# A change to a kernel

A Trainium2 kernel in Tile. Each change is traced through the code before it is run; then its result is given, and at the end why.

## The inputs

From the reference program:

~~~python
D_MODEL = 2048
BATCH = 1
SEQ = 512
DEPTH = 1
PLE_DIM = 256
MIX_WIDTH = D_MODEL
LRU_WIDTH = MIX_WIDTH // 2
LRU_BLOCKS = 16
LRU_BLOCK_DIM = LRU_WIDTH // LRU_BLOCKS
CONV_WIDTH = 4
LRU_C = 8.0
HEAD_DIM = 64
N_HEADS = (MIX_WIDTH - LRU_WIDTH) // HEAD_DIM
N_KV = 4
HEADS_PER_KV = N_HEADS // N_KV
KV_W = N_KV * HEAD_DIM
CMP_LEN = 32
CMP_STRIDE = 16
CMP_HIDDEN = 256
SEL_BLOCK = 64
N_SELECT = 16
N_LOCAL_FORCED = 2
WINDOW = 512
Q_BLOCK = 128
SEL_Q_CHUNK = 32
N_BUCKETS = 32
MAX_DISTANCE = 128
D_FF = 4 * D_MODEL
NORM_EPS = 1e-6
NEG_INF = -1e30
FORCE_SCORE = 1e4
IN_SIZES = (LRU_WIDTH, LRU_WIDTH, N_HEADS * HEAD_DIM, KV_W, KV_W, KV_W, KV_W, KV_W, KV_W, 3 * N_HEADS)
IN_DIM = sum(IN_SIZES)
SPLIT_POINTS = tuple(int(v) for v in np.cumsum(IN_SIZES)[:-1])
kernel_name = "hymba_rglru_nsa_hybrid_layer"
~~~

The reference program's inputs, by name, type and shape:

~~~text
x: float32 [1, 512, 2048]
p: float32 [1, 1, 512, 256]
norm_mix_pre: float32 [1, 2048]
norm_mix_post: float32 [1, 2048]
norm_mlp_pre: float32 [1, 2048]
norm_mlp_post: float32 [1, 2048]
w_in: float32 [1, 2048, 4656]
conv_w: float32 [1, 4, 1024]
conv_b: float32 [1, 1024]
lru_wa: float32 [1, 16, 64, 64]
lru_ba: float32 [1, 16, 64]
lru_wx: float32 [1, 16, 64, 64]
lru_bx: float32 [1, 16, 64]
lru_lambda: float32 [1, 1024]
cmp_pe_k: float32 [1, 32, 64]
cmp_w1_k: float32 [1, 2048, 256]
cmp_w2_k: float32 [1, 256, 64]
cmp_pe_v: float32 [1, 32, 64]
cmp_w1_v: float32 [1, 2048, 256]
cmp_w2_v: float32 [1, 256, 64]
rel_bias: float32 [32, 16]
gnorm_lru: float32 [1, 1024]
gnorm_nsa: float32 [1, 1024]
w_out: float32 [1, 2048, 2048]
mlp_w1: float32 [1, 2048, 8192]
mlp_w2: float32 [1, 8192, 2048]
ple_gate: float32 [1, 2048, 2048]
ple_proj: float32 [1, 256, 2048]
~~~

## The kernel

This version passes the check below. Parts that the changes do not touch are left out, as marked.

~~~python
import math
from contextlib import ExitStack
import numpy as np
import concourse.bass as bass
import concourse.tile as tile
from concourse import mybir
F32 = mybir.dt.float32
F32R = mybir.dt.float32r
AF = mybir.ActivationFunctionType
ALU = mybir.AluOpType
AX = mybir.AxisListType
P = 128
S = 512
D = 2048
KT = D // P
DFF = 8192
LW = 1024
NH = 16
NG = 4
R = 4
HD = 64
NB = 4
NCMP = 31
# ... lines 24 to 26 left out
FC = 8
NCHUNK = DFF // P // FC
NTAB = 1039
VW = 280
H = S // 2
PRIO = 20000
HL = 5
ORDER = (1, 2, 6, 7, 5, 4, 3)
GC1 = 0.7978845608028654 * 0.044715
GC0 = 0.7978845608028654
V_MIXPRE, V_MIXPOST, V_MLPPRE, V_MLPPOST = 0, 16, 32, 48
V_GLRU, V_GNSA, V_CW, V_CB, V_BA, V_BX, V_LAM = 64, 72, 80, 112, 120, 128, 136
V_N = 144
def f32(ap):
    return ap.bitcast(F32)
def rev(ap):
    dims = [list(d) for d in ap.ap]
    step, n = dims[-1]
    dims[-1] = [-step, n]
    return bass.AP(tensor=ap.tensor, offset=ap.offset + step * (n - 1), ap=dims)
class Build:
    def __init__(self, tc, ctx, A, out):
        self.tc, self.nc, self.ctx, self.A, self.out = tc, tc.nc, ctx, A, out
    def pool(self, name, bufs=1, side=None, space=None, ctx=None):
        kw = {}
        if side is not None:
            kw["side"] = side
        if space is not None:
            kw["space"] = space
        else:
            kw["reuse_waits"] = "tile"
        return (ctx or self.ctx).enter_context(self.tc.tile_pool(name=name, bufs=bufs, **kw))
    def split(self, hi, lo, src, gain=None):
        nc = self.nc
        if gain is None:
            nc.scalar.activation(hi, src, AF.Copy)
            nc.vector.tensor_tensor(lo, src, f32(hi), op=ALU.subtract)
        else:
            nc.scalar.activation(hi, src, AF.Copy, scale=gain)
            nc.vector.scalar_tensor_tensor(lo, src, gain, f32(hi), op0=ALU.mult, op1=ALU.subtract)
    def wload(self, src, n):
        nc = self.nc
        raw = self.wp.tile([P, 1024], F32, tag="wraw", name="wraw", bufs=3)
        hi = self.wp.tile([P, 1024], F32R, tag="whi", name="whi", bufs=self.wbufs)
        lo = self.wp.tile([P, 1024], F32R, tag="wlo", name="wlo", bufs=self.wbufs)
        nc.sync.dma_start(raw[:, :n], src)
        self.split(hi[:, :n], lo[:, :n], raw[:, :n])
        return hi, lo
    def mm3(self, ps, whi, wlo, ahi, alo, start, stop):
        mm = self.nc.tensor.matmul
        mm(ps, whi, ahi, start=start, stop=False)
        mm(ps, whi, alo, start=False, stop=False)
        mm(ps, wlo, ahi, start=False, stop=stop)
    def gemm(self, pss, srcs, acts):
        nk = len(acts)
        for h in range(0, nk, 8):
            n = min(8, nk - h)
            ws = [self.wload(s[:, h * P:(h + n) * P], n * P) for s in srcs]
            for kk in range(n):
                k = h + kk
                for ps, (hi, lo) in zip(pss, ws):
                    self.mm3(ps, hi[:, kk * P:(kk + 1) * P], lo[:, kk * P:(kk + 1) * P],
                             acts[k][0], acts[k][1], k == 0, k == nk - 1)
    def acc(self, tag="mm"):
        return self.ps.tile([P, S], F32, tag=tag, name="ps_" + tag, bufs=self.psb[tag])
    def sumsq(self, accs, src, first, tmp=None):
        nc = self.nc
        if first:
            nc.scalar.activation(accs, src, AF.Square)
        else:
            sq = self.sp.tile([P, S], F32, tag="sq", name="sq", bufs=1) if tmp is None else tmp
            nc.scalar.activation(sq, src, AF.Square)
            nc.gpsimd.tensor_tensor(accs, accs, sq, op=ALU.add)
    def rms(self, accs, n, name):
# ... lines 101 to 107 stand in the diff
        nc.scalar.activation(s, v, AF.Sqrt)
        nc.vector.reciprocal(r0, s)
        nc.vector.tensor_tensor(e, r0, r0, op=ALU.mult)
        nc.vector.tensor_tensor(e, e, v, op=ALU.mult)
        nc.vector.tensor_scalar(e, e, -0.5, 1.5, op0=ALU.mult, op1=ALU.add)
        nc.vector.tensor_tensor(r, e, r0, op=ALU.mult)
        ps2 = self.acc("t")
        for t in range(NB):
            nc.tensor.matmul(ps2[:, t * P:(t + 1) * P], r[:, t:t + 1].to_broadcast([P, P]), self.ident,
                             start=True, stop=True)
# ... lines 118 to 123 stand in the diff
        wctx, pctx = ExitStack(), ExitStack()
        self.sp = self.pool("stat", ctx=wctx)
        self.wp = self.pool("w", ctx=wctx)
        self.ps = self.pool("ps", space=bass.MemoryType.PSUM, ctx=pctx)
        self.dp = self.pool("dram", space=bass.MemoryType.DRAM)
        self.psb = {"mm": 3, "s": 2, "t": 2, "o": 1}
        self.wbufs = 3
        cp = self.cp
        self.vec = cp.tile([P, V_N], F32, name="vec")
        nc.sync.dma_start(self.vec, A["vecs"])
# ... lines 134 to 139 stand in the diff
        apool = self.pool("a", side=RIGHT, ctx=actx)
        ahi = apool.tile([P, KT, S], F32R, name="ahi")
        alo = apool.tile([P, KT, S], F32R, name="alo")
        acts = [(ahi[:, k, :], alo[:, k, :]) for k in range(KT)]
        with ExitStack() as c0:
            xp = self.pool("x", ctx=c0)
            for k in range(KT):
                xt = xp.tile([P, S], F32, tag="xt", name="xt", bufs=8)
                nc.sync.dma_start(xt, A["xT"][:, k, :])
                self.split(ahi[:, k, :], alo[:, k, :], xt, gain=self.vec[:, V_MIXPRE + k:V_MIXPRE + k + 1])
                self.sumsq(self.sacc[0], xt, k == 0)
# ... lines 151 to 157 stand in the diff
        with ExitStack() as c2:
            self.ap = self.pool("attn", ctx=c2)
            self.compress_phase(acts)
            with ExitStack() as c3:
                self.v_phase(ahi, alo, self.pool("vtmp", ctx=c3))
            self.ap = self.pool("heads", ctx=c2)
            self.kcd = self.ap.tile([P, 2, R, P], F32R, name="kcd")
            nc.vector.memset(f32(self.kcd), 0.0)
            self.vcb = self.ap.tile([P, R, P], F32R, name="vcb")
            nc.vector.memset(f32(self.vcb), 0.0)
            for g in range(NG):
                self.qk_phase(g, acts)
# ... lines 170 to 176 stand in the diff
            self.yacc = [self.yall[:, m // 8, m % 8, :] for m in range(KT)]
            ylctx = ExitStack()
            ylp = self.pool("yl", side=RIGHT, ctx=ylctx)
            yl = []
            for i in range(8):
                t = ylp.tile([P, S], F32, tag="ylt", name="ylt", bufs=2)
                nc.sync.dma_start(t, self.ylru_d[i])
                hi = ylp.tile([P, S], F32R, name=f"ylhi{i}")
                lo = ylp.tile([P, S], F32R, name=f"yllo{i}")
                self.split(hi, lo, t, gain=self.vec[:, V_GLRU + i:V_GLRU + i + 1])
                yl.append((hi, lo))
            for m in range(KT):
                ps = self.acc()
                self.gemm([ps], [A["w_out"][m][:, :LW]], yl)
                nc.vector.tensor_tensor(self.yacc[m], ps, RL, op=ALU.mult)
        with ExitStack() as c3:
            op = self.pool("o", ctx=c3)
            yo = []
            for i in range(8):
                t = op.tile([P, S], F32, tag="ot", name="ot", bufs=3)
                nc.sync.dma_start(t, self.o_d[i])
                self.sumsq(self.sacc[0], t, i == 0)
                hi = op.tile([P, S], F32R, name=f"ohi{i}")
# ... lines 200 to 206 stand in the diff
                t = op.tile([P, S], F32, tag="ot2", name="ot2", bufs=2)
                nc.vector.tensor_tensor(t, ps, RN, op=ALU.mult)
# ... lines 209 to 258 stand in the diff
        if i == 1:
            nc.gpsimd.tensor_tensor(y11, y12, y11, op=ALU.subtract)
        elif i == 2:
            nc.vector.tensor_tensor(t2, y22, y11, op=ALU.subtract)
        elif i == 3:
            nc.gpsimd.tensor_tensor(y12, y22, y12, op=ALU.subtract)
        else:
            nc.vector.tensor_tensor(y21, y21, t2, op=ALU.subtract)
    def combo_split(self, p, Y, t2, u):
        y11, y12, y21, y22 = Y[:, 0, :, :H], Y[:, 0, :, H:], Y[:, 1, :, :H], Y[:, 1, :, H:]
        src = {1: y11, 2: y21, 6: t2, 7: y12, 5: y11, 3: y22, 4: y21}[p]
        self.split(u[:, :, 0, :], u[:, :, 1, :], src)
    def ple_proj(self, cmb, wp):
        nc, A = self.nc, self.A
        pT = wp.tile([P, 2, S], F32, tag="raw", name="pT", bufs=5)
        nc.sync.dma_start(pT, A["pT"])
        u = []
        for k in range(2):
            u.append(cmb.tile([P, 2, S], F32R, tag="cmb", name="pu", bufs=24))
            self.split(u[k][:, 0], u[k][:, 1], pT[:, k])
        for mg in range(4):
            raw = wp.tile([P, 2, 4, P], F32, tag="raw", name="raw", bufs=5)
            nc.sync.dma_start(raw.rearrange("p k j n -> p (k j n)"), A["ple_proj"][mg])
            pss = [self.ps.tile([P, S], F32, tag="pr", name="pr", bufs=7) for _ in range(4)]
            for k in range(2):
                hi = wp.tile([P, 4, P], F32R, tag="shi", name="shi", bufs=HL)
                lo = wp.tile([P, 4, P], F32R, tag="slo", name="slo", bufs=HL)
                self.split(hi, lo, raw[:, k])
                for j in range(4):
                    self.mm3(pss[j], hi[:, j], lo[:, j], u[k][:, 0], u[k][:, 1], k == 0, k == 1)
            for j in range(0, 4, 2):
                t = wp.tile([P, 2, S], F32, tag="wsum", name="ppo", bufs=3)
                for i in range(2):
# ... lines 292 to 357 stand in the diff
        def snap(st, nm):
            st[nm] = T["sn"].tile([P, H], F32, tag="sn" + nm, name="sn" + nm, bufs=1)
# ... lines 360 to 366 stand in the diff
            elif p == 2:
                v.tensor_tensor(z1[:, :H], ps, st["p1"], op=ALU.add)
            elif p == 6:
                v.tensor_tensor(snap(st, "u2"), ps, st["p1"], op=ALU.add)
            elif p == 7:
                v.tensor_tensor(snap(st, "u3"), ps, st["u2"], op=ALU.add)
            elif p == 5:
                v.tensor_tensor(snap(st, "u4"), ps, st["u2"], op=ALU.add)
                v.tensor_tensor(z2[:, H:], ps, st["u3"], op=ALU.add)
            elif p == 4:
                v.tensor_tensor(z2[:, :H], ps, st["u3"], op=ALU.add)
# ... lines 378 to 383 stand in the diff
                if z is not None:
# ... lines 385 to 441 stand in the diff
            for a in range(2):
# ... lines 443 to 449 stand in the diff
            if i == 2:
# ... lines 451 to 460 stand in the diff
                offs = ((-20, (-13, -12, -12, -11, -11, -10, -10, -9, -8, -8, -7)),
                        (-6, (-3, -3, -2, -1, -1, 0, 0, 1, 2, 3, 4)))
            else:
                offs = ((-51, (-49, -48, -48, -45, -43, -41, -39, -37, -35, -33, -31)),
                        (-29, (-26, -24, -24, -20, -18, -16, -14, -5, -4, -3, -2)))
            for g2, (ol, os) in enumerate(offs):
                at(cb + ol, load_y, c, 2 * g2)
                for o, x in zip(os, (1, 2, -1, -3, -2, 6, -4, 7) + ORDER[4:]):
                    if x < 0:
                        at(cb + o, sum_b, -x)
                    else:
# ... lines 472 to 523 stand in the diff
        n = NTAB
        oh = bp.tile([NBUCK + 1, n], F32, name="oh")
        nc.gpsimd.dma_start(oh, A["onehot"])
        rb = bp.tile([NBUCK + 1, NH], F32, name="rb")
        nc.vector.memset(rb[NBUCK:NBUCK + 1, :], NEG)
        nc.gpsimd.dma_start(rb[:NBUCK, :], A["rel_bias"])
        bv = bp.tile([NH, n], F32, name="bv")
        for o in range(0, n, S):
            w = min(S, n - o)
            ps = self.acc("s")
            nc.tensor.matmul(ps[:NH, :w], rb, oh[:, o:o + w], start=True, stop=True)
            nc.scalar.activation(bv[:, o:o + w], ps[:NH, :w], AF.Copy, scale=-1.0)
        self.bv_d = self.dp.tile([NH, n], F32, name="bv_d")
        nc.gpsimd.dma_start(self.bv_d, bv)
    def bias_ap(self, h, off, step, rows):
        t = self.bv_d
        return bass.AP(tensor=t.tensor, offset=t.offset + h * NTAB + off, ap=[[step, rows], [1, S]])
    def softplus(self, pool):
        nc = self.nc
        sp = pool.tile([P, 8, 8], F32, name="spt")
        lam = self.vec[:, V_LAM:V_LAM + 8]
        al, e, d, s, s2, q, mx = (sp[:, i, :] for i in range(7))
        v = nc.vector
        v.tensor_scalar(mx, lam, -1.0, 0.0, op0=ALU.mult, op1=ALU.max)
        v.scalar_tensor_tensor(al, mx, 2.0, lam, op0=ALU.mult, op1=ALU.add)
        nc.scalar.activation(e, al, AF.Exp, scale=-1.0)
        v.tensor_scalar(d, e, 2.0, None, op0=ALU.add)
        v.reciprocal(d, d)
        v.tensor_tensor(s, e, d, op=ALU.mult)
        v.tensor_tensor(s2, s, s, op=ALU.mult)
        v.tensor_scalar(q, s2, 1.0 / 15, None, op0=ALU.mult)
        for c in (13, 11, 9, 7, 5, 3):
            v.scalar_tensor_tensor(q, q, 1.0 / c, s2, op0=ALU.add, op1=ALU.mult)
        v.scalar_tensor_tensor(q, q, 1.0, s, op0=ALU.add, op1=ALU.mult)
        v.scalar_tensor_tensor(q, q, 2.0, mx, op0=ALU.mult, op1=ALU.add)
        self.sp8 = self.cp.tile([P, 2, 8], F32, name="sp8")
        v.tensor_scalar(self.sp8[:, 0, :], q, 8.0, None, op0=ALU.mult)
        v.tensor_scalar(self.sp8[:, 1, :], q, -8.0, None, op0=ALU.mult)
    def lru_phase(self, acts):
        nc, A = self.nc, self.A
        V = self.vec
        with ExitStack() as c1:
            lp = self.pool("lru", ctx=c1)
            gw = {}
            for nm in ("lru_wa", "lru_wx"):
                hi = lp.tile([P, 1024], F32R, name=nm + "hi")
                lo = lp.tile([P, 1024], F32R, name=nm + "lo")
                raw = lp.tile([P, 1024], F32, tag="graw", name="graw", bufs=1)
                nc.sync.dma_start(raw, A[nm])
                self.split(hi, lo, raw)
                gw[nm] = (hi, lo)
            def tl(tag, bufs=2, dt=F32, w=S):
                return lp.tile([P, w], dt, tag=tag, name="l_" + tag, bufs=bufs)
            for i in range(8):
                col = lambda o: V[:, o + i:o + i + 1]
                ps = self.acc()
                self.gemm([ps], [A["w_in"][i]], acts)
                up = tl("up", w=S + 3)
                nc.vector.memset(up[:, :3], 0.0)
                nc.vector.tensor_tensor(up[:, 3:], ps, self.R1, op=ALU.mult)
                xc = tl("xc")
                cw = [V[:, V_CW + 8 * k + i:V_CW + 8 * k + i + 1] for k in range(4)]
                nc.vector.tensor_scalar(xc, up[:, 0:S], cw[0], col(V_CB), op0=ALU.mult, op1=ALU.add)
                for k in range(1, 4):
                    nc.vector.scalar_tensor_tensor(xc, up[:, k:k + S], cw[k], xc, op0=ALU.mult, op1=ALU.add)
                xh, xl = tl("xh", dt=F32R), tl("xl", dt=F32R)
                self.split(xh, xl, xc)
                r, ig = tl("r"), tl("ig")
                for nm, dst, bo in (("lru_wa", r, V_BA), ("lru_wx", ig, V_BX)):
                    pg = self.acc("s")
                    hi, lo = gw[nm]
                    self.mm3(pg, hi[:, i * P:(i + 1) * P], lo[:, i * P:(i + 1) * P], xh, xl, True, True)
                    nc.scalar.activation(dst, pg, AF.Sigmoid, bias=col(bo))
                a, th = tl("a"), tl("th")
                nc.scalar.activation(a, r, AF.Exp, scale=self.sp8[:, 1, i:i + 1])
                nc.scalar.activation(th, r, AF.Tanh, scale=self.sp8[:, 0, i:i + 1])
                nc.scalar.activation(r, a, AF.Square)
                nc.vector.scalar_tensor_tensor(th, r, 1.0, th, op0=ALU.add, op1=ALU.mult)
                nc.scalar.activation(th, th, AF.Sqrt)
# ... lines 603 to 605 left out
                nc.vector.tensor_tensor_scan(h, a, th, 0.0, op0=ALU.mult, op1=ALU.add)
                ps = self.acc()
                self.gemm([ps], [A["w_in"][8 + i]], acts)
                zg, z2 = tl("zg"), tl("z2")
                nc.vector.tensor_tensor(zg, ps, self.R1, op=ALU.mult)
                nc.scalar.activation(z2, zg, AF.Square)
                nc.gpsimd.tensor_scalar(z2, z2, GC1, GC0, op0=ALU.mult, op1=ALU.add)
                nc.gpsimd.tensor_tensor(z2, z2, zg, op=ALU.mult)
                nc.scalar.activation(z2, z2, AF.Tanh)
                nc.vector.scalar_tensor_tensor(z2, z2, 1.0, zg, op0=ALU.add, op1=ALU.mult)
                nc.vector.scalar_tensor_tensor(h, h, 0.5, z2, op0=ALU.mult, op1=ALU.mult)
                nc.sync.dma_start(self.ylru_d[i], h)
                self.sumsq(self.sacc[1], h, i == 0)
    def compress_phase(self, acts):
        nc, A, ap = self.nc, self.A, self.ap
        N = NG * NCMP
        self.vct = ap.tile([P, NG, HD], F32, name="vct")
        self.kcT = ap.tile([P, NG, NCMP], F32, name="kcT")
        with ExitStack() as c:
            kp = self.pool("cmp", ctx=c)
# ... lines 626 to 633 left out
            for kv in range(2):
                ck = kp.tile([P, NG, S], F32, tag="ck", name="ck", bufs=2)
                for j in range(2):
                    ps = self.acc()
                    self.gemm([ps], [A["w_in"][16 + 2 * kv + j]], acts)
                    for e in range(2):
                        src, rr = ps[64 * e:64 * e + 64, :], self.R1[64 * e:64 * e + 64, :]
                        g = 2 * j + e
                        nc.vector.tensor_tensor(ck[0:64, g, :], src, rr, op=ALU.mult)
                        nc.vector.tensor_tensor(ck[64:128, g, :S - 1], src[:, 1:], rr[:, 1:], op=ALU.mult)
                bh = kp.tile([P, 16, NG, NCMP], F32R, tag="bh", name="bh", bufs=1)
                bl = kp.tile([P, 16, NG, NCMP], F32R, tag="bl", name="bl", bufs=1)
                for j in range(16):
                    src = ck[:, :, 2 * j:2 * j + 16 * (NCMP - 1) + 1:16]
# ... lines 648 to 651 left out
                for q in range(4):
                    hi, lo = self.wload(A["cmp_w1_v" if kv else "cmp_w1_k"][:, q * 1024:(q + 1) * 1024], 1024)
                    for jj in range(4):
# ... lines 655 to 658 left out
                        mm = nc.tensor.matmul
# ... lines 660 to 691 left out
    def v_phase(self, ahi, alo, vp):
        nc, A, ap = self.nc, self.A, self.ap
# ... lines 694 to 698 left out
        for c in range(2):
            pss = [self.acc(t) for t in ("mm", "mm", "mm", "o")]
            k0 = 0
            while k0 < KT:
                n = min(3, KT - k0)
                hi, lo = self.wload(A["w_v"][c][:, k0 * VW:(k0 + n) * VW], n * VW)
                for kk in range(n):
                    k = k0 + kk
                    sl = slice(kk * VW, (kk + 1) * VW)
                    for t in range(NB):
                        o, mm = pss[t][:, :VW], nc.tensor.matmul
# ... lines 710 to 714 left out
            for t in range(NB):
                src = pss[t][:, :256].rearrange("p (b d) -> p b d", d=HD)
                rc = self.r1[:, t:t + 1]
                hi, lo = (self.vv[:, t, 4 * c:4 * c + 4, i * HD:(i + 1) * HD] for i in range(2))
# ... lines 719 to 730 left out
    def qk_phase(self, g, acts):
        nc, A, ap = self.nc, self.A, self.ap
# ... lines 733 to 744 left out
        ps = self.acc()
        self.gemm([ps], [A["w_in"][20 + 3 * g + 2]], acts)
        t = ap.tile([P, S], F32, tag="qt", name="kt", bufs=1)
        nc.vector.tensor_tensor(t, ps, self.R1, op=ALU.mult)
        self.KH = ap.tile([P, 2, S], F32R, tag="kh", name="kh", bufs=1)
        self.KL = ap.tile([P, 2, S], F32R, tag="kl", name="kl", bufs=1)
        for b in range(2):
            src = slice(64 * b, 64 * b + 64)
# ... lines 753 to 756 left out
    def group_attention(self, g):
        nc, A, ap = self.nc, self.A, self.ap
        mm = nc.tensor.matmul
# ... lines 760 to 769 left out
        for r in range(R):
            pr = slice(32 * r, 32 * r + 32)
# ... lines 772 to 786 left out
        nc.scalar.activation(pc, pc, AF.Exp, scale=-1.0)
# ... lines 788 to 800 left out
        for r in range(R):
# ... lines 802 to 805 left out
            st = ap.tile([P, 2, NB, 2], F32, tag="st", name="st", bufs=2)
# ... lines 807 to 825 left out
                    pt_ = ap.tile([P, n], F32, tag=f"P{qt}", name="P", bufs=3)
# ... lines 827 to 842 left out
            def evict(pt, n):
                hi = ap.tile([P, S], F32R, tag="pth", name="pth", bufs=4)
                lo = ap.tile([P, S], F32R, tag="ptl", name="ptl", bufs=4)
                self.split(hi[:, :n], lo[:, :n], pt[:, :n])
                return hi, lo
            last = None
            def pv_mm(kt, b, hl, o):
                vs = self.vv[:, kt, 2 * g + b, :]
                n = S - kt * P
                for x in hl:
                    nonlocal last
                    last = (po[:, :n], vs, x[:, o:o + n])
                    work.append(last)
            work = []
            for b in range(2):
# ... lines 858 to 865 left out
                hl = evict(pt, S)
# ... lines 867 to 873 left out
            hl = evict(pt, S)
# ... lines 875 to 901 left out
def layout(i):
    A = {}
# ... lines 904 to 912 left out
    base = 2 * LW + LW
# ... lines 914 to 927 left out
        A[n] = b.reshape(P, 1024)
    A["cmp_pe"] = np.stack([i[n][0].reshape(16, P).T for n in ("cmp_pe_k", "cmp_pe_v")], axis=1)
    for n in ("cmp_w1_k", "cmp_w1_v"):
        A[n] = i[n][0].reshape(16, P, 256).transpose(1, 0, 2).reshape(P, 16 * 256)
# ... lines 932 to 936 left out
    A["mlp_w1"] = _tiles(i["mlp_w1"][0])
    A["mlp_w2"] = np.stack([_tiles(x) for x in i["mlp_w2"][0].reshape(NCHUNK, FC * P, D)])
    A["ple_gate"] = _tiles(i["ple_gate"][0])
# ... lines 940 to 955 left out
    A = {n: np.ascontiguousarray(a) for n, a in layout({k: np.asarray(v) for k, v in inputs.items()}).items()}
# ... lines 957 to 961 left out
~~~

## The check

Each version is built for the chip and then run in the instruction-level simulator with its race detector on. The run must end, and the outputs must be finite and agree with the reference within bounds. A version can fail by a data race, a semaphore race, a deadlock, NaN or inf, wrong values, a read of memory that it has not written, or a refusal by the build. The simulator fills memory that was never written with NaN and refuses most reads of bytes that still belong to an earlier tile. Tile gives a tile its slot at its first write; tiles of one tag take their slots in the order in which the code first writes them, while other ready work may be reordered; a deadlock over slots is found when the kernel is built. The race detector takes semaphore waits and drains, with what follows from them, as order. Queue order serves between TensorE's matmuls and transposes, except in the row-tile case below; on another engine it does not order a compute instruction's write after an earlier compute instruction's read, whatever the distance. It also counts as data races, when nothing orders them, two engines on one PSUM bank and 32-partition quadrant, reads included; two matmuls from different row tiles of one tiling mode into one bank and quadrant; and two Pool instructions in which different Q7 cores both read or both write the same 16 partitions, the cores being counted from each operand's start partition. A wait on an engine's compute instruction covers its earlier compute instructions. Most reads of SBUF or PSUM bytes last written under another tensor's name are refused, padding included.

## Change 1, to the kernel above

~~~diff
--- before.py
+++ after.py
@@ -101,7 +101,9 @@
         nc = self.nc
         ps = self.acc("t")
         for t in range(NB):
-            nc.tensor.matmul(ps[:, t:t + 1], accs[:, t * P:(t + 1) * P], self.ones, start=True, stop=True)
+            for i, a in enumerate(accs):
+                nc.tensor.matmul(ps[:, t:t + 1], a[:, t * P:(t + 1) * P], self.ones,
+                                 start=i == 0, stop=i == len(accs) - 1)
         sm = self.cp.tile([P, 6, NB], F32, tag="rsm" + name, name="rsm" + name)
         v, s, r0, e, r, _ = (sm[:, i, :] for i in range(6))
         nc.vector.tensor_scalar(v, ps[:, :NB], 1.0 / n, EPS, op0=ALU.mult, op1=ALU.add)
@@ -118,6 +120,8 @@
         rb = self.cp.tile([P, S], F32, tag="rb", name="rb" + name, bufs=1)
         nc.scalar.activation(rb, ps2, AF.Copy)
         return r, rb
+    def sqrt_table(self):
+        self.nc.scalar.activation(self.scrap, self.ones, AF.Sqrt)
     def run(self):
         tc, nc, A = self.tc, self.nc, self.A
         self.cp = self.pool("const")
@@ -134,6 +138,7 @@
         self.ident = cp.tile([P, P], F32, name="ident")
         self.ones = cp.tile([P, 1], F32, name="ones")
         nc.vector.memset(self.ones, 1.0)
+        self.scrap = cp.tile([P, 1], F32, name="scrap")
         self.sacc = [self.sp.tile([P, S], F32, name=f"sacc{i}", tag="sacc", bufs=2) for i in range(2)]
         RIGHT, LEFT = "right", "left"
         actx = ExitStack()
@@ -151,7 +156,7 @@
             nc.sync.dma_start(self.ident, A["ident"])
             self.bias_tables(c0)
             self.softplus(xp)
-        self.r1, self.R1 = self.rms(self.sacc[0], D, "a")
+        self.r1, self.R1 = self.rms([self.sacc[0]], D, "a")
         self.ylru_d = self.dp.tile([8, P, S], F32, name="ylru_d")
         self.o_d = self.dp.tile([8, P, S], F32, name="o_d")
         self.lru_phase(acts)
@@ -170,7 +175,7 @@
                 if g == NG - 1:
                     actx.close()
                 self.group_attention(g)
-            RL = self.rms(self.sacc[1], LW, "l")[1]
+            RL = self.rms([self.sacc[1]], LW, "l")[1]
             yctx = ExitStack()
             yp = self.pool("y", side=RIGHT, ctx=yctx)
             self.yall = yp.tile([P, 2, KT // 2, S], F32, name="yall")
@@ -200,7 +205,7 @@
                 lo = op.tile([P, S], F32R, name=f"olo{i}")
                 self.split(hi, lo, t, gain=self.vec[:, V_GNSA + i:V_GNSA + i + 1])
                 yo.append((hi, lo))
-            RN = self.rms(self.sacc[0], LW, "n")[1]
+            RN = self.rms([self.sacc[0]], LW, "n")[1]
             for m in range(KT):
                 ps = self.acc()
                 self.gemm([ps], [A["w_out"][m][:, LW:]], yo)
@@ -209,50 +214,13 @@
                 nc.vector.tensor_tensor(self.yacc[m], self.yacc[m], t, op=ALU.add)
                 self.sumsq(self.sacc[1], self.yacc[m], m == 0)
         ylctx.close()
-        RO = self.rms(self.sacc[1], D, "o")[1]
+        RO = self.rms([self.sacc[1]], D, "o")[1]
         wctx.close()
         pctx.close()
-        h1_d = self.h1_d = self.dp.tile([KT, P, S], F32, name="h1_d")
-        self.f_d = self.dp.tile([DFF // P, P, S], F32, name="f_d")
         with ExitStack() as cm:
             self.ps = self.pool("ps2", space=bass.MemoryType.PSUM, ctx=cm)
             self.psb = {"t": 1}
-            self.mlp(cm, h1_d, RO, yctx)
-            RF = self.rms(self.msum, D, "f")[1]
-            yctx = self.ybctx
-        self.ps = self.pool("ps3", space=bass.MemoryType.PSUM)
-        self.psb = {"mm": 4, "s": 1, "t": 2, "o": 1}
-        self.wp = self.pool("w3")
-        with ExitStack() as c6:
-            gp = self.pool("g", ctx=c6)
-            ahi = gp.tile([P, KT, S], F32R, name="a3hi")
-            alo = gp.tile([P, KT, S], F32R, name="a3lo")
-            acts = [(ahi[:, k, :], alo[:, k, :]) for k in range(KT)]
-            for k in range(KT):
-                ht = gp.tile([P, S], F32, tag="ht", name="ht", bufs=4)
-                nc.sync.dma_start(ht, h1_d[k])
-                t = gp.tile([P, S], F32, tag="yt", name="yt3", bufs=2)
-                eng = nc.gpsimd if k % 2 else nc.vector
-                eng.tensor_tensor(t, self.yacc[k], RF, op=ALU.mult)
-                nc.vector.scalar_tensor_tensor(self.yacc[k], t, self.vec[:, V_MLPPOST + k:V_MLPPOST + k + 1], ht,
-                                               op0=ALU.mult, op1=ALU.add)
-                self.split(ahi[:, k, :], alo[:, k, :], self.yacc[k])
-            m = 0
-            while m < KT:
-                w = 2 if m == 0 else 1
-                pss = [self.acc() for _ in range(w)]
-                self.gemm(pss, [A["ple_gate"][m + i] for i in range(w)], acts)
-                for i, ps in enumerate(pss):
-                    sg = gp.tile([P, S], F32, tag="sg", name="sg", bufs=2)
-                    nc.scalar.activation(sg, ps, AF.Sigmoid)
-                    pp = gp.tile([P, S], F32, tag="pp", name="pp", bufs=3)
-                    nc.sync.dma_start(pp, self.pp_d[m + i])
-                    ot = gp.tile([P, S], F32, tag="fo", name="fo", bufs=3)
-                    nc.vector.tensor_tensor(ot, sg, pp, op=ALU.mult)
-                    nc.vector.tensor_tensor(ot, ot, self.yacc[m + i], op=ALU.add)
-                    nc.sync.dma_start(self.out[:, m + i, :], ot)
-                m += w
-        yctx.close()
+            self.back(cm, RO, yctx)
     def combo_sum(self, i, Y, t2):
         nc = self.nc
         y11, y12, y21, y22 = Y[:, 0, :, :H], Y[:, 0, :, H:], Y[:, 1, :, :H], Y[:, 1, :, H:]
@@ -292,66 +260,76 @@
                     nc.scalar.activation(t[:, i], pss[j + i], AF.Copy)
                 m = 4 * mg + j
                 nc.sync.dma_start(self.pp_d[m:m + 2].rearrange("a p n -> p a n"), t)
-    def mlp(self, cm, h1_d, RO, yctx):
+    def back(self, cm, RO, yctx):
         nc, A, tc = self.nc, self.A, self.tc
         v, g, act = nc.vector, nc.gpsimd, nc.scalar
+        V = self.vec
+        self.h1_d = self.dp.tile([KT, P, S], F32, name="h1_d")
+        self.f_d = self.dp.tile([DFF // P, P, S], F32, name="f_d")
         self.pp_d = self.dp.tile([KT, P, S], F32, name="pp_d")
-        self.msum = self.pool("stat2", ctx=cm).tile([P, S], F32, name="msum")
+        msum = self.pool("stat2", ctx=cm).tile([P, S], F32, name="msum")
         wp = self.pool("wm", ctx=cm)
         t2p = self.pool("t2", ctx=cm)
         cmb = self.pool("cmb", ctx=cm)
-        cA = ExitStack()
-        cmb2 = self.pool("cmb2", ctx=cA)
-        self.ybctx = ExitStack()
+        x2 = ExitStack()
+        xp = self.pool("x2", ctx=x2)
         self.ple_proj(cmb, wp)
         prio = tc.high_priority(offset=PRIO)
         prio.__enter__()
-        with ExitStack() as c5:
-            xp = self.pool("x2", ctx=c5)
-            for k in range(KT):
-                xt = xp.tile([P, S], F32, tag="xt", name="xt2", bufs=2)
-                nc.sync.dma_start(xt, A["xT"][:, k, :])
-                y = self.yall[:, k // 8, k % 8, :]
-                eng = g if k % 3 == 2 else v
-                eng.tensor_tensor(y, y, RO, op=ALU.mult)
-                v.scalar_tensor_tensor(y, y, self.vec[:, V_MIXPOST + k:V_MIXPOST + k + 1], xt,
-                                       op0=ALU.mult, op1=ALU.add)
-                nc.sync.dma_start(h1_d[k], y)
-                self.sumsq(self.msum, y, k == 0, xt)
-        RM = self.rms(self.msum, D, "m")[1]
         region = tc.manual_schedule()
         region.__enter__()
         T = {}
         hooks = {}
+        L = HL - 1
+        strips = []
         def at(j, fn, *a):
             hooks.setdefault(j, []).append((fn, a))
+        def raw_tile():
+            return wp.tile([P, 1024], F32, tag="raw", name="raw", bufs=5)
+        def sum_tile(name="wsum"):
+            return wp.tile([P, 1024], F32, tag="wsum", name=name, bufs=3)
+        def unit(pool=cmb, shape=(P, 2, 2, H), bufs=24):
+            return pool.tile(list(shape), F32R, tag="cmb", name="cmb", bufs=bufs)
+        def bank():
+            return self.ps.tile([P, 2, H], F32, tag="pr", name="pr", bufs=7)
+        def load_p(q, src, i, c):
+            q[i, c] = raw_tile()
+            nc.sync.dma_start(q[i, c], src[i][:, c * 1024:(c + 1) * 1024])
+        def add_plain(base, src, acts, evict):
+            q = {}
+            st = {"ps": {}}
+            for c in range(2):
+                for i in range(4):
+                    at(base + 8 * c + i - (12 if c == 0 else 11), load_p, q, src, i, c)
+            for s in range(4):
+                for i in range(4):
+                    strips.append(("plain", q, acts, i, s, evict, st))
         def load_a(q, m, nm):
-            r, c = (0, 1)[nm[0] == "2"], (0, 1)[nm[1] == "2"]
-            q[nm] = wp.tile([P, 1024], F32, tag="raw", name="raw", bufs=5)
+            r, c = int(nm[0]) - 1, int(nm[1]) - 1
+            q[nm] = raw_tile()
             nc.sync.dma_start(q[nm], A["mlp_w1"][m + r][:, c * 1024:(c + 1) * 1024])
         def load_b(q, c, m):
             for r in range(2):
-                t = wp.tile([P, 1024], F32, tag="raw", name="raw", bufs=5)
+                t = raw_tile()
                 nc.sync.dma_start(t, A["mlp_w2"][c][m + r])
                 q[f"{r + 1}1"], q[f"{r + 1}2"] = t[:, :512], t[:, 512:]
         def sums(q, n, which):
             if which == 1:
+                t = sum_tile()
+                q["s1"] = t[:, :n]
                 if n == 512:
-                    t = wp.tile([P, 1024], F32, tag="wsum", name="wsum", bufs=3)
-                    q["s1"], q["s2"] = t[:, :512], t[:, 512:]
-                else:
-                    q["s1"] = wp.tile([P, 1024], F32, tag="wsum", name="wsum", bufs=3)
+                    q["s2"] = t[:, n:]
                 g.tensor_tensor(q["s1"], q["21"], q["22"], op=ALU.add)
             elif which == 2:
                 if n != 512:
-                    q["s2"] = wp.tile([P, 1024], F32, tag="wsum", name="wsum", bufs=3)
+                    q["s2"] = sum_tile()
                 g.tensor_tensor(q["s2"], q["s1"], q["11"], op=ALU.subtract)
                 g.tensor_tensor(q["21"], q["11"], q["21"], op=ALU.subtract)
             else:
                 g.tensor_tensor(q["s2"], q["12"], q["s2"], op=ALU.subtract)
         NAME = {1: "11", 2: "12", 6: "s2", 7: "21", 5: "s1", 3: "s2", 4: "22"}
-        strips = []
-        def add_pair(n, q, units, sink, st):
+        def add_pair(n, q, units, sink):
+            st = {}
             for p in ORDER:
                 for s in range(n // 512):
                     strips.append((n, q, units, p, s, sink, st))
@@ -360,7 +338,7 @@
             return st[nm]
         def z_evict(p, ps, st):
             if p == 1:
-                st["z"] = T["z"].tile([P, 2, S], F32, tag="z", name="z", bufs=2)
+                st["z"] = T["sn"].tile([P, 2, S], F32, tag="z", name="z", bufs=2)
             z1, z2 = st["z"][:, 0, :], st["z"][:, 1, :]
             if p == 1:
                 act.activation(snap(st, "p1"), ps, AF.Copy)
@@ -378,6 +356,43 @@
             else:
                 v.tensor_tensor(z1[:, H:], ps, st["u4"], op=ALU.add)
             return st["z"].rearrange("p a n -> p (a n)") if p == ORDER[-1] else None
+        up = [unit(shape=(P, 2, S)) for _ in range(KT)]
+        sq_last = []
+        def h1_step(k):
+            xt = xp.tile([P, S], F32, tag="xt", name="xt2", bufs=7)
+            nc.sync.dma_start(xt, A["xT"][:, k, :])
+            y = self.yall[:, k // 8, k % 8, :]
+            (g if k % 8 in (1, 3, 4, 6, 7) else v).tensor_tensor(y, y, RO, op=ALU.mult)
+            v.scalar_tensor_tensor(xt, y, V[:, V_MIXPOST + k:V_MIXPOST + k + 1], xt, op0=ALU.mult, op1=ALU.add)
+            act.activation(y, xt, AF.Copy, scale=V[:, V_MLPPRE + k:V_MLPPRE + k + 1])
+            self.split(up[k][:, 0], up[k][:, 1], y)
+            nc.sync.dma_start(self.h1_d[k], xt)
+            T["xt", k] = xt
+        def h1_square(k):
+            xt = T["xt", k]
+            if k == 0:
+                act.activation(msum, xt, AF.Square)
+            else:
+                act.activation(xt, xt, AF.Square)
+                if k == KT - 1:
+                    sq_last.append(xt)
+                else:
+                    g.tensor_tensor(msum, msum, xt, op=ALU.add)
+        def h1_norm():
+            self.sqrt_table()
+            T["RM"] = self.rms([msum] + sq_last, D, "m")[1]
+            x2.close()
+            T["c2"] = ExitStack()
+            T["cmb2"] = self.pool("cmb2", ctx=T["c2"])
+        def plain_a(i, ps, st):
+            if i % 2 == 0:
+                st["z"] = sum_tile("fz")
+            t = st["z"][:, (i % 2) * S:(i % 2 + 1) * S]
+            v.tensor_tensor(t, ps, T["RM"], op=ALU.mult)
+            v.scalar_tensor_tensor(t, t, 0.0, t, op0=ALU.max, op1=ALU.mult)
+            if i % 2:
+                nc.sync.dma_start(self.f_d[i - 1:i + 1].rearrange("a p n -> p a n"),
+                                  st["z"].rearrange("p (a n) -> p a n", a=2))
         def sink_a(m):
             def f(p, ps, st):
                 z = z_evict(p, ps, st)
@@ -385,57 +400,43 @@
                     v.scalar_tensor_tensor(z, z, 0.0, z, op0=ALU.max, op1=ALU.mult)
                     nc.sync.dma_start(self.f_d[m:m + 2].rearrange("a p n -> p a n"), st["z"])
             return f
-        def sink_b(c, m):
-            def f(p, ps, st):
-                z = z_evict(p, ps, st)
-                if z is not None:
-                    y = self.yb[m // 2]
-                    if c == 0:
-                        act.activation(y, z, AF.Copy)
-                    else:
-                        g.tensor_tensor(y, y, z, op=ALU.add)
-                    if c == NCHUNK - 1:
-                        for i in (m, m + 1):
-                            self.sumsq(self.msum, self.yacc[i], i == 0, st["z"][:, i - m, :])
-            return f
         ua = {}
         def prep_a(p):
-            pool = cmb2 if p == 3 else cmb
-            ua[p] = [pool.tile([P, 2, 2, H], F32R, tag="cmb", name="cmb", bufs=4 if p == 3 else 24)
-                     for _ in range(4)]
+            own = p == ORDER[-1]
+            ua[p] = [unit(T["cmb2"] if own else cmb, bufs=4 if own else 24) for _ in range(4)]
             for gk in range(0, 8, 2):
-                for a, b in {1: [(0, 0)], 2: [(1, 0)], 6: [(0, 1), (1, 1)]}.get(p, []):
-                    for i in range(2):
-                        k = 8 * a + gk + i
-                        t = self.yall[:, a, gk + i, b * H:(b + 1) * H]
-                        v.scalar_tensor_tensor(t, t, self.vec[:, V_MLPPRE + k:V_MLPPRE + k + 1],
-                                               RM[:, b * H:(b + 1) * H], op0=ALU.mult, op1=ALU.mult)
                 Y, t2 = self.yall[:, :, gk:gk + 2, :], None
+                for a, b, e in {1: [(0, 0, v)], 2: [(1, 0, v)], 6: [(0, 1, g), (1, 1, g)]}.get(p, []):
+                    t = Y[:, a, :, b * H:(b + 1) * H]
+                    e.tensor_tensor(t, t, T["RM"][:, b * H:(b + 1) * H].unsqueeze(1).to_broadcast([P, 2, H]),
+                                    op=ALU.mult)
                 if p == 6:
                     t2 = t2p.tile([P, 2, H], F32, tag="t2", name="t2", bufs=1)
-                    self.combo_sum(1, Y, t2)
-                    self.combo_sum(2, Y, t2)
-                    self.combo_sum(4, Y, t2)
-                    self.combo_sum(3, Y, t2)
+                    for i in (1, 2, 4, 3):
+                        self.combo_sum(i, Y, t2)
                 self.combo_split(p, Y, t2, ua[p][gk // 2])
         def post_prep():
             yctx.close()
+            self.ybctx = ExitStack()
             T["sn"] = self.pool("sn", side="right", ctx=self.ybctx)
-            T["z"] = T["sn"]
-        L = HL - 1
+        add_plain(0, [A["mlp_w1"][m] for m in range(4)], up, plain_a)
+        for k in range(KT):
+            at(k - 4, h1_step, k)
+            at(k - 2, h1_square, k)
+        at(14, h1_norm)
         npa = DFF // P // 2
-        for i in range(npa):
-            q, b = {}, 14 * i
-            add_pair(1024, q, ua, sink_a(2 * i), {})
+        for i in range(2, npa):
+            q, b = {}, 16 + 14 * (i - 2)
+            add_pair(1024, q, ua, sink_a(2 * i))
             for nm, o in (("11", -12), ("12", -11), ("21", -10), ("22", -9)):
-                at(b + o, load_a, q, 2 * i, nm)
-            at(b - 8, sums, q, 1024, 1)
-            at(b - 6, sums, q, 1024, 2)
+                at(b + (o if i > 2 else o // 2), load_a, q, 2 * i, nm)
+            at(b - (8 if i > 2 else 4), sums, q, 1024, 1)
+            at(b - (6 if i > 2 else 3), sums, q, 1024, 2)
             at(b + 6 - L, sums, q, 1024, 4)
         for i, p in enumerate(ORDER):
-            at(max(0, 2 * i - 1), prep_a, p)
-        at(2 * len(ORDER) - 2, post_prep)
-        base = 14 * npa
+            at(14 + max(1, 2 * i), prep_a, p)
+        at(14 + 2 * len(ORDER), post_prep)
+        base = len(strips)
         ub = [{} for _ in range(NCHUNK)]
         def load_y(c, gk):
             T["fy"] = Y = T["sn"].tile([P, 2, 2, S], F32, tag="fy", name="fy", bufs=1)
@@ -443,7 +444,7 @@
                 k0 = c * FC + 4 * a + gk
                 nc.sync.dma_start(Y[:, a], self.f_d[k0:k0 + 2].rearrange("a p n -> p a n"))
         def prep_b(c, p):
-            u = cmb.tile([P, 2, 2, H], F32R, tag="cmb", name="cmb", bufs=24)
+            u = unit()
             ub[c].setdefault(p, []).append(u)
             self.combo_split(p, T["fy"], T.get("t2"), u)
         def sum_b(i):
@@ -451,10 +452,37 @@
                 T["t2"] = t2p.tile([P, 2, H], F32, tag="t2", name="t2", bufs=1)
             self.combo_sum(i, T["fy"], T.get("t2"))
         def open_y():
-            cA.close()
+            T["c2"].close()
             yp = self.pool("y2", side="right", ctx=self.ybctx)
-            self.yb = [yp.tile([P, 2 * S], F32, name=f"yc{m}") for m in range(KT // 2)]
-            self.yacc = [self.yb[m // 2][:, (m % 2) * S:(m % 2 + 1) * S] for m in range(KT)]
+            T["yb"] = [yp.tile([P, 2 * S], F32, name=f"yc{m}") for m in range(KT // 2)]
+        def y_of(m):
+            return T["yb"][m // 2][:, (m % 2) * S:(m % 2 + 1) * S]
+        def b_square(m, st):
+            z = st["z"].rearrange("p a n -> p (a n)")
+            act.activation(z, T["yb"][m // 2], AF.Square)
+            for i in range(2):
+                zi = z[:, i * S:(i + 1) * S]
+                if m == KT - 2:
+                    sq_last.append(zi)
+                elif m + i == 0:
+                    g.tensor_scalar(msum, zi, 1.0, 1.0, op0=ALU.mult, op1=ALU.mult)
+                else:
+                    g.tensor_tensor(msum, msum, zi, op=ALU.add)
+        def sink_b(c, m):
+            def f(p, ps, st):
+                z = z_evict(p, ps, st)
+                if z is not None:
+                    y = T["yb"][m // 2]
+                    if c == 0:
+                        act.activation(y, z, AF.Copy)
+                    else:
+                        (v if c == NCHUNK - 1 else g).tensor_tensor(y, y, z, op=ALU.add)
+                    if c == NCHUNK - 1:
+                        if m == KT - 2:
+                            b_square(m, st)
+                        else:
+                            at(T["j"] + 3, b_square, m, st)
+            return f
         for c in range(NCHUNK):
             cb = base + 56 * c
             if c == 0:
@@ -472,52 +500,128 @@
                         at(cb + o, prep_b, c, x)
             for i in range(KT // 2):
                 q, b = {}, cb + 7 * i
-                add_pair(512, q, ub[c], sink_b(c, 2 * i), {})
+                add_pair(512, q, ub[c], sink_b(c, 2 * i))
                 at(b - 13, load_b, q, c, 2 * i)
                 at(b - 9, sums, q, 512, 1)
                 at(b - 8, sums, q, 512, 2)
                 at(b + 3 - L, sums, q, 512, 4)
+        last = len(strips)
+        ug = []
+        T["h"] = {}
+        def load_h(k, n):
+            if n == 4:
+                t = T["sn"].tile([P, 2, 2, S], F32, tag="fy", name="hy", bufs=1).rearrange("p a b n -> p (a b) n")
+            else:
+                t = T["sn"].tile([P, 2, S], F32, tag="z", name="hz", bufs=2)
+            nc.sync.dma_start(t, self.h1_d[k:k + n].rearrange("a p n -> p a n"))
+            for i in range(n):
+                T["h"][k + i] = t[:, i, :]
+        def b_norm():
+            T["RF"] = self.rms([msum] + sq_last, D, "f")[1]
+        def h2_step(k):
+            y = y_of(k)
+            (g if k % 2 else v).tensor_tensor(y, y, T["RF"], op=ALU.mult)
+            v.scalar_tensor_tensor(y, y, V[:, V_MLPPOST + k:V_MLPPOST + k + 1], T["h"][k], op0=ALU.mult, op1=ALU.add)
+            ug.append(unit(shape=(P, 2, S)))
+            self.split(ug[k][:, 0], ug[k][:, 1], y)
+        def load_pp(m):
+            t = T["sn"].tile([P, 2, S], F32, tag="z", name="pz", bufs=2)
+            nc.sync.dma_start(t, self.pp_d[m:m + 2].rearrange("a p n -> p a n"))
+            T["pp", m], T["pp", m + 1] = t[:, 0], t[:, 1]
+        def plain_g(m0):
+            def f(i, ps, st):
+                m = m0 + i
+                t = sum_tile("og")[:, :S]
+                act.activation(t, ps, AF.Sigmoid)
+                v.tensor_tensor(t, t, T["pp", m], op=ALU.mult)
+                v.tensor_tensor(t, t, y_of(m), op=ALU.add)
+                nc.sync.dma_start(self.out[:, m, :], t)
+            return f
+        at(last - 30, load_h, 0, 4)
+        at(last, self.sqrt_table)
+        at(last, b_norm)
+        for k in range(4, 8, 2):
+            at(last, load_h, k, 2)
+        for k in range(KT):
+            at(last + max(0, k - 3), h2_step, k)
+        at(last + 1, load_h, 8, 4)
+        at(last + 4, load_h, 12, 2)
+        at(last + 6, load_h, 14, 2)
+        for m in range(0, KT, 4):
+            b = len(strips)
+            add_plain(b, [A["ple_gate"][m + i] for i in range(4)], ug, plain_g(m))
+            at(b + 12, load_pp, m)
+            at(b + 13, load_pp, m + 2)
         N = len(strips)
         hl = {}
         def split_strip(j):
-            n, q, units, p, s, sink, st = strips[j]
+            kind, q, units, p, s = strips[j][:5]
             hi = wp.tile([P, 512], F32R, tag="shi", name="shi", bufs=HL)
             lo = wp.tile([P, 512], F32R, tag="slo", name="slo", bufs=HL)
-            self.split(hi, lo, q[NAME[p]][:, s * 512:(s + 1) * 512])
+            if kind == "plain":
+                src = q[p, s // 2][:, (s % 2) * 512:(s % 2 + 1) * 512]
+            else:
+                src = q[NAME[p]][:, s * 512:(s + 1) * 512]
+            self.split(hi, lo, src)
             hl[j] = (hi, lo)
-        bank, done, wait = [], [], []
-        for j in range(min(hooks), N + 2):
+        def plain_mm(j, k):
+            _, q, units, i, s, evict, st = strips[j]
+            if i not in st["ps"]:
+                st["ps"][i] = bank().rearrange("p a n -> p (a n)")
+            hi, lo = hl[j]
+            u = units[4 * s + k]
+            self.mm3(st["ps"][i], hi[:, k * P:(k + 1) * P], lo[:, k * P:(k + 1) * P], u[:, 0], u[:, 1],
+                     s + k == 0, s == 3 and k == 3)
+        cur, wait = [], []
+        j = min(hooks)
+        while j < N or wait:
+            T["j"] = j
+            if j in (base, last):
+                for w in wait:
+                    w[0](*w[1:4])
+                wait = []
+                if j == base:
+                    open_y()
             for fn, a in hooks.pop(j, []):
                 fn(*a)
-            if j == base:
-                for w in wait:
-                    w[0](*w[1:])
-                wait = []
-                open_y()
             if 0 <= j + L < N:
                 split_strip(j + L)
-            if "z" in T:
-                for w in wait[:2]:
-                    w[0](*w[1:])
-                wait = wait[2:]
+            for _ in range(2):
+                if wait and ("RM" if wait[0][4] else "sn") in T:
+                    w = wait.pop(0)
+                    w[0](*w[1:4])
             if 0 <= j < N:
-                n, q, units, p, s, sink, st = strips[j]
-                if s == 0:
-                    if not bank:
-                        bank = [self.ps.tile([P, 2, H], F32, tag="pr", name="pr", bufs=7)]
-                    ps = bank[0][:, len(bank) - 1, :]
-                    bank.append((sink, p, ps, st))
-                hi, lo = hl.pop(j)
-                u = units[p][2 * s:2 * s + 2]
-                last = n // 512 - 1
-                for k in range(4):
-                    self.mm3(ps, hi[:, k * P:(k + 1) * P], lo[:, k * P:(k + 1) * P], u[k // 2][:, k % 2, 0, :],
-                             u[k // 2][:, k % 2, 1, :], s + k == 0, s == last and k == 3)
-                if s == last and (len(bank) == 3 or j == N - 1):
-                    wait += bank[1:]
-                    bank = []
+                kind, q, units, p, s, sink, st = strips[j]
+                if kind == "plain":
+                    if s == 0 and p == 0:
+                        for k in range(4):
+                            for i in range(4):
+                                plain_mm(j + i, k)
+                    elif s:
+                        for k in range(4):
+                            plain_mm(j, k)
+                    if s == 3:
+                        wait.append((sink, p, st["ps"][p], st, True))
+                else:
+                    nk = kind // 512
+                    if s == 0:
+                        if not cur:
+                            cur = [bank()]
+                        cur.append((sink, p, cur[0][:, len(cur) - 1, :], st, False))
+                    ps = cur[-1][2]
+                    hi, lo = hl.pop(j)
+                    u = units[p][2 * s:2 * s + 2]
+                    for k in range(4):
+                        self.mm3(ps, hi[:, k * P:(k + 1) * P], lo[:, k * P:(k + 1) * P], u[k // 2][:, k % 2, 0, :],
+                                 u[k // 2][:, k % 2, 1, :], s + k == 0, s == nk - 1 and k == 3)
+                    if s == nk - 1 and (len(cur) == 3 or j == last - 1):
+                        wait += cur[1:]
+                        cur = []
+            j += 1
+        assert not hooks
         region.__exit__(None, None, None)
         prio.__exit__(None, None, None)
+        self.ybctx.close()
     def bias_tables(self, c0):
         nc, A = self.nc, self.A
         bp = self.pool("bias", ctx=c0)
~~~

### Trace

1. Hunks in order.
 - `rms`: `accs` becomes a list; matmuls accumulate per column `t` in the PSUM tile of tag "t".
 - `sqrt_table`, `scrap`: a [P,1] write into the const pool.
 - Callers pass `[self.sacc[i]]`.
 - The ple-gate phase and the pools "ps3", "w3" and "g" go; `back` replaces `mlp`.
 - `back` head: `msum`, pools wm, t2, cmb and x2; helpers for tags "raw" (5 slots), "wsum" (3), "cmb" (24), "pr" (7).
 - New `h1_step`, `h1_square`, `h1_norm`, `plain_a`, and a list `sq_last`.
 - `sink_b` moves; `b_square` and `y_of` are added; `open_y` closes `T["c2"]`.
 - Ple gate as strips: `load_h`, `b_norm`, `h2_step`, `load_pp`, `plain_g`.
 - Main loop: plain strips, `cur`, `wait`, final `self.ybctx.close()`.

2. `rms` accumulation. For t=0, matmul i=0 has start and the last i has stop, then t=1 starts. The Trainium skill's PSUM page says a starting matmul clears the written bits of the whole bank in its quadrants, not the data. Group t is finished before group t+1 opens, so columns 0..t keep their sums. With a one-element list the flags equal the old ones. Operands are [P,128] F32 slices and `self.ones`, legal from SBUF.

3. `scrap` is only written, by ScalarE; its source `ones` is memset at the start. Nothing reads it. Closed by `self.scrap = cp.tile(...)`.

4. PSUM count: tag "t" has 1 bank and "pr" 7, which makes 8. In `rms`, `ps` is last read by the `tensor_scalar` into `v`, before `ps2` needs the slot. The plain strips take 4 of the 7 "pr" banks. They are evicted once "RM" is in T (j=14), and strips 12 to 15 join `wait` from j=12. Closed.

5. The one-slot tag "rb" holds RO, then RM, then RF. RO's last read is `h1_step(15)` at j=11; RM is made at j=14. RM's readers are `prep_a` (j=15 to 26) and the `plain_a` evictions, well before RF at `last`. Closed.

6. Plain strips, first trips. `split_strip(j+L)` with L=4 gives strip 0 at j=-4 and strip 4 at j=0. At j=0 the mm loop needs `hl[0..3]`, present, and `up[0..3]`; `h1_step(3)` ran at j=-1. At j=4 it needs `up[4..7]`, and step 7 is at j=3. At j=12 it needs `up[12..15]`, and step 15 is at j=11. Closed.

7. "cmb" slots: `pu` 2 and `up` 16 make 18. `prep_a(1)` at j=15 adds 4, total 22. `prep_a(2)` at j=16 needs 26, and the earliest owners are the two `pu` and then `up` tiles, whose last readers are the strips through j=15. Closed. ORDER[-1]=3 goes to `cmb2`, 4 tiles of 4 KiB.

8. "raw" slots at the start. After the `ple_proj` tiles, the c=0 loads run at j=-12 to -9 and c=1 at j=i-3. Slots: q00, q10, q20, q30, q01, so q11 at j=-2 takes q00's slot. q00 is last read by the split of strip 4, at j=0. Is anything needed for that split behind q11 on the sync queue? At j=-2 the hooks include `load_p` q11, then `h1_step(2)`, whose `xt` DMA comes later on the same queue. ScalarE's `h1_step(2)` work precedes the strip-4 split on its queue. If the sync order is strictly as written, q11 waits for the split, the split stands behind the ScalarE work on xt2, and xt2 stands behind q11: a cycle. If the scheduler may let the ready xt2 load pass q11, there is no cycle. Whether `tc.manual_schedule()` forbids that is not printed, so this stays possible, not certain.

9. `h1_square`. For k=0 `msum` is written; k=1..14 square in place and add; k=15 does `sq_last.append(xt)`. At j=14 `h1_norm` runs `self.rms([msum] + sq_last, ...)`, with sq_last = [xt15]. Its sum is complete. Then `x2.close()` ends the pool holding xt15, and `T["cmb2"]` opens on the freed space: x2 used 7 × 2 KiB = 14 KiB, cmb2 is 4 × 4 KiB = 16 KiB from the same place in the stack.

10. Is `sq_last` emptied before its second use? It is created once, `sq_last = []`. Its uses are the append in `h1_square`, `[msum] + sq_last` in `h1_norm`, `sq_last.append(zi)` in `b_square` and `[msum] + sq_last` in `b_norm`. `h1_norm` does not clear it, and no hidden line can, since the name is new here. At `b_norm` the last pair has run: at m=14 `b_square` appends two slices of z. The list is [xt15, z14, z15], so `rms` receives [msum, xt15, z14, z15].

11. Consequence. The matmul with `a` = xt15 adds a read of a tile whose pool was closed at j=14, at j=`last`, thousands of strips later. A tile's release depends on all its accessors. xt15's release therefore follows the `b_norm` matmul. The `cmb2` tiles of `prep_a(3)` at j=26 are first written into x2's space and must await that release. But `b_norm` needs z14 and z15, which come from strips that read f_d, which come from strips reading `ua[3]` in `cmb2`. So cmb2's first write waits for xt15's release, which waits for b_norm, which waits on results computed from cmb2: a cycle over slots, found at build. If the release were instead fixed at the pool's close, the read would hit bytes last written as cmb2 tiles and be refused. If nothing checked, RF would carry a foreign sum. No schedule saves it.

12. Remaining places. `b_square` at m=0 uses GpSimd `tensor_scalar` on `msum` from SBUF, with scalars 1.0 and 1.0, both mult: a copy, legal. The m=14 squares run at once in `sink_b`, and the flush at `j in (base, last)` precedes the hooks at `last`, so z14 and z15 exist before `b_norm`. For pairs m<14 `b_square` is set at `T["j"]+3`. `load_h` 0 to 3 takes "fy" at last-30. The "raw" wait repeats at last-2: q11 waits for the strip last+4 split at j=last, and `h2_step` 0 to 3, ahead of that split, read h tiles loaded at last-30, so no cycle there.

13. Weighing. The certain fault is the uncleared `sq_last`, which makes `b_norm` read xt15 after `x2.close()`. It most likely shows as a circular wait over the space that cmb2 takes from x2; a refused read of foreign bytes is the second possibility. The raw and xt order of step 8 would also be a cyclic wait. The forecast is a deadlock at build.

Verdict before the run: it deadlocks (chance of passing: 3 in 100).

### Result

The version deadlocked.

~~~text
DeadlockException: Deadlock detected!
Tile raw_7286 (needed by I-7287, InstDMACopy from kernel.py::297) is waiting for a slot of tag 'raw' (without tag= or offset=, a tile's tag is its name) of pool 'wm' (bufs=5); all of that tag's slots are held by raw_7252, raw_7254, raw_7256, raw_7258, raw_7272.
If the tiles on a line above must be live at the same time, raise bufs= for their tag or give some of them another tag.
  line 1062, in kernel: build(nc, A)
  line 1054, in build: with tile.TileContext(nc) as tc:
~~~

## Trying a fix

Step 8: raw_7286 is q11, loaded at j=-2; raw_7252 to raw_7258 are q00 to q30, raw_7272 is q01. At `last`, q21 likewise precedes hz4, which `h2_step(4)` needs before q10's final split. Here a load into an occupied slot must not stand ahead of an xt or h load on the same queue that the slot's freeing split waits for, so the fix puts these loads after the freeing splits. Steps 10 and 11's `sq_last` needs clearing.

~~~diff
--- before.py
+++ after.py
@@ -301,5 +301,5 @@
             for c in range(2):
                 for i in range(4):
-                    at(base + 8 * c + i - (12 if c == 0 else 11), load_p, q, src, i, c)
+                    at(base + 8 * c + i - 8, load_p, q, src, i, c)
             for s in range(4):
                 for i in range(4):
@@ -382,4 +382,5 @@
             self.sqrt_table()
             T["RM"] = self.rms([msum] + sq_last, D, "m")[1]
+            sq_last.clear()
             x2.close()
             T["c2"] = ExitStack()
~~~

Loads of the second half now stand at base to base+3. Each of q11, q21 and q31 follows the split that frees its slot, and precedes its own split by four steps. Loads of the next block's first half, at base+8 to base+11, also follow their freeing splits. The cleared list leaves `b_norm` with msum and the two z slices. Five slots suffice at both joins. The risk is a further fault in the "wsum" rotation or the pool reuse, hidden until now. Chance of passing: 74 in 100.

The patched version passed the check.

The pass confirms that the moved loads and the cleared `sq_last` together cure the fault for the check; the patched version was not run on a chip. Neither edit, nor the claimed cycle through q21 and `h2_step(4)`, was tested alone. The patch gives up load lead: first-half loads move four steps later, second-half loads three. That is more than needed for q[0,1] and for the first block's first half.

## Why change 1 failed

The code and the message give the rule: where issue keeps the written order, a load into an occupied slot must not stand ahead of work that the slot's last read waits for. Before the change, the pair loads stood at steps by which five slots sufficed. The new plain blocks keep four tiles open across their strips, and their load offsets did not allow for that.

On a chip. The build stops while the instructions are being ordered, so no program exists and nothing reaches a chip.

The trace in hindsight. The outcome was reached by a wrong leading cause: steps 10, 11 and 13 blamed `sq_last`, while the message names the raw tag. Step 8 had the real cycle but left it "possible, not certain"; the result settles that doubt.

The `sq_last` cycle was never run alone. The patched version has `sq_last.clear()`, so it does not have that fault.

Step 5: "`prep_a` (j=15 to 26)" is too wide as a range of RM's readers; `prep_a` reads RM only for p=1, 2 and 6, at j=15, 16 and 18. Step 11: "thousands of strips later" is false; `last` is 16+420+448=884, so it is 870 steps after j=14.

Step 12 tested only the first gate block's q11, and its "no cycle there" missed q21 at last-1. It also missed first-half loads written ahead of the last read of a slot they need: q[3,0] of the first gate block at last-9, against the `sums` hook at last-8, and q[1,0], q[2,0] and q[3,0] of the later blocks at b-11, b-10 and b-9, against splits at b-8, b-7 and b-6. The patch moves the first to last-5 and the others to b-7, b-6 and b-5. These waits are not shown to close a cycle, and none was run alone.

To carry over. When loads are placed by hand under a manual schedule, compare for each load beyond the tag's slot count its hook step with the step that issues the last read of the slot it reuses, and look for work between them that waits on the same queue.
